# A change to a kernel

A Trainium2 kernel in Tile. Each change is traced through the code before it is run; then its result is given, and at the end why.

## The inputs

From the reference program:

~~~python
D_MODEL = 2048
BATCH = 1
SEQ = 1024
DEPTH = 1
HEAD_DIM = 64
N_Q_HEADS = D_MODEL // 128
N_KV_HEADS = 4
Q_PER_KV = N_Q_HEADS // N_KV_HEADS
ATTN_W = N_Q_HEADS * HEAD_DIM
KV_W = N_KV_HEADS * HEAD_DIM
WINDOW = 128
BLOCK = 128
SSM_W = D_MODEL // 2
GROUP = 16
N_GROUPS = SSM_W // GROUP
STATE = 64
IN_SIZES = (ATTN_W, KV_W, KV_W, ATTN_W, SSM_W, SSM_W, D_MODEL, D_MODEL)
IN_W = sum(IN_SIZES)
NORM_EPS = 1e-6
kernel_name = "hybrid_swa_sink_s5_gated_merge"
_drawn_inputs = setup_inputs
def setup_inputs(seed: int = 0) -> dict:
    key = jax.random.key(seed)
    ks = jax.random.split(key, 20)
    f32 = jnp.float32
    n = jnp.arange(STATE, dtype=f32)
    x = jax.random.normal(ks[0], (BATCH, SEQ, D_MODEL), f32)
    norm_w = 1.0 + 0.02 * jax.random.normal(ks[1], (D_MODEL,), f32)
    w_in = jax.random.normal(ks[2], (D_MODEL, IN_W), f32) * D_MODEL ** -0.5
    q_norm_w = 1.0 + 0.02 * jax.random.normal(ks[3], (HEAD_DIM,), f32)
    k_norm_w = 1.0 + 0.02 * jax.random.normal(ks[4], (HEAD_DIM,), f32)
    sinks = jax.random.normal(ks[5], (N_Q_HEADS,), f32)
    w_attn_proj = jax.random.normal(ks[6], (ATTN_W, D_MODEL), f32) * ATTN_W ** -0.5
    A_re = -0.5 + 0.01 * jax.random.normal(ks[7], (N_GROUPS, STATE), f32)
    A_im = math.pi * n[None, :] + 0.01 * jax.random.normal(ks[8], (N_GROUPS, STATE), f32)
    log_dt = jax.random.uniform(ks[9], (N_GROUPS,), f32, math.log(1e-3), math.log(1e-1))
    b_scale = (2.0 * GROUP) ** -0.5
    B_re = jax.random.normal(ks[10], (N_GROUPS, STATE, GROUP), f32) * b_scale
    B_im = jax.random.normal(ks[11], (N_GROUPS, STATE, GROUP), f32) * b_scale
    c_scale = (2.0 * STATE) ** -0.5
    C_re = jax.random.normal(ks[12], (N_GROUPS, GROUP, STATE), f32) * c_scale
    C_im = jax.random.normal(ks[13], (N_GROUPS, GROUP, STATE), f32) * c_scale
    D_skip = jax.random.normal(ks[14], (N_GROUPS, GROUP), f32)
    w_glu = jax.random.normal(ks[15], (SSM_W, 2 * SSM_W), f32) * SSM_W ** -0.5
    b_glu = 0.01 * jax.random.normal(ks[16], (2 * SSM_W,), f32)
    w_ssm_proj = jax.random.normal(ks[17], (SSM_W, D_MODEL), f32) * SSM_W ** -0.5
    w_out = jax.random.normal(ks[18], (D_MODEL, D_MODEL), f32) * D_MODEL ** -0.5
    return {"x": x, "norm_w": norm_w, "w_in": w_in, "q_norm_w": q_norm_w,
            "k_norm_w": k_norm_w, "sinks": sinks, "w_attn_proj": w_attn_proj,
            "A_re": A_re, "A_im": A_im, "log_dt": log_dt, "B_re": B_re, "B_im": B_im,
            "C_re": C_re, "C_im": C_im, "D_skip": D_skip, "w_glu": w_glu,
            "b_glu": b_glu, "w_ssm_proj": w_ssm_proj, "w_out": w_out}
def setup_inputs(seed=0):
    import zlib
    import numpy as np
    out = dict(_drawn_inputs(seed))
    spreads = {}
    factors = {'norm_w': 8.0,
     'q_norm_w': 8.0,
     'k_norm_w': 8.0,
     'sinks': 120.986,
     'A_re': 64.0,
     'A_im': 64.0,
     'log_dt': 64.0,
     'B_re': 64.0,
     'B_im': 64.0,
     'C_re': 64.0,
     'C_im': 64.0,
     'b_glu': 56.206}
    for name, (base, spread) in spreads.items():
        noise = np.random.default_rng([zlib.crc32(name.encode()), seed]).standard_normal(out[name].shape)
        drawn = base * np.exp(spread * noise) if base else spread * noise
        out[name] = __import__('jax').numpy.asarray(drawn.astype(out[name].dtype))
    for name, factor in factors.items():
        out[name] = (out[name] * factor).astype(out[name].dtype)
    return out
~~~

## The kernel

This version passes the check below. Parts that the changes do not touch are left out, as marked.

~~~python
import math
from contextlib import ExitStack
import numpy as np
import concourse.bass as bass
import concourse.tile as tile
from concourse import mybir
F32 = mybir.dt.float32
F32R = mybir.dt.float32r
I32 = mybir.dt.int32
U32 = mybir.dt.uint32
AF = mybir.ActivationFunctionType
ALU = mybir.AluOpType
AX = mybir.AxisListType
PSUM = bass.MemoryType.PSUM
DRAM = bass.MemoryType.DRAM
D = 2048
T = 1024
TH = 512
KT = 16
KC = 8
NG = 64
GB = 16
NCH = 128
NEG = -1e30
MAGIC = 12582912.0
RSQ = 1597463007.0
def _build(nc, tc, I, OUT, ctx):
    V, S, G, PE = nc.vector, nc.scalar, nc.gpsimd, nc.tensor
    cp = ctx.enter_context(tc.tile_pool(name="c", bufs=1))
    wp = ctx.enter_context(tc.tile_pool(name="w", bufs=2))
    hp = ctx.enter_context(tc.tile_pool(name="h", bufs=16))
    sp = ctx.enter_context(tc.tile_pool(name="s", bufs=3))
    pm = ctx.enter_context(tc.tile_pool(name="pm", bufs=3, space=PSUM))
    dp = ctx.enter_context(tc.tile_pool(name="d", bufs=1, space=DRAM))
# ... lines 35 to 43 stand in the diff
    def const(name, shape, pool=cp):
        t = pool.tile(list(shape), F32, name="c_" + name, bufs=1)
        nc.gpsimd.dma_start(t, I[name])
        return t
    nw = cp.tile([128, KT], F32, name="nw")
    nc.scalar.dma_start(nw, I["nw"])
    def load_const_r(name, shape):
        raw = sp.tile(list(shape), F32, tag="ev", name="cr_" + name)
        nc.gpsimd.dma_start(raw, I[name])
        t = atp.tile(list(shape), F32R, name="c_" + name, bufs=1)
        V.tensor_copy(t, raw)
        return t
    rstd = [cp.tile([128, TH], F32, name=f"rstd{h}") for h in range(2)]
    def split(src, hi, lo, src2=None):
        S.copy(hi, src)
        V.tensor_tensor(lo, src if src2 is None else src2, hi.bitcast(F32), op=ALU.subtract)
    def rsqrt(y, s, t):
        yi = y.bitcast(I32)
        V.tensor_scalar(yi, s.bitcast(I32), 1, None, op0=ALU.logical_shift_right)
        V.tensor_scalar(yi, yi, -1.0, RSQ, op0=ALU.mult, op1=ALU.add)
        for _ in range(3):
            V.tensor_tensor(t, y, y, op=ALU.mult)
            V.scalar_tensor_tensor(t, t, -0.5, s, op0=ALU.mult, op1=ALU.mult)
            V.scalar_tensor_tensor(y, t, 1.5, y, op0=ALU.add, op1=ALU.mult)
    def load_x(kt, h, tag="x", q=None):
        t = sp.tile([128, TH], F32, tag=tag, bufs=2 if tag == "x" else 3, name="x")
        (q or nc.sync).dma_start(t, I["xT"][kt, :, h * TH:(h + 1) * TH])
        return t
    def load_w(src, parts=1, hi=None, lo=None):
        raw = wp.tile([128, KC, 128], F32, tag="raw", name="wraw")
        if hi is None:
            hi = wp.tile([128, KC, 128], F32R, tag="whi", name="whi")
            lo = wp.tile([128, KC, 128], F32R, tag="wlo", name="wlo")
        for i in range(parts):
            k = slice(i * KC // parts, (i + 1) * KC // parts)
            nc.sync.dma_start(raw[:, k], src[:, k])
            split(raw[:, k], hi[:, k], lo[:, k])
        return hi, lo
    def proj(srcs, rh, rl, done=None):
        if done is not None:
            return done
        ps = pm.tile([128, TH], F32, tag="m", name="ps")
        last = len(srcs) * KC - 1
        for ci, src in enumerate(srcs):
            with tc.high_priority():
                hi, lo = load_w(src)
            for kk in range(KC):
                kt = ci * KC + kk
                PE.matmul(ps, hi[:, kk, :], rh[kt], start=(kt == 0), stop=False)
                PE.matmul(ps, hi[:, kk, :], rl[kt], start=False, stop=False)
            for kk in range(KC):
                kt = ci * KC + kk
                PE.matmul(ps, lo[:, kk, :], rh[kt], start=False, stop=(kt == last))
            yield
        return ps
    def win(n):
        return [I["w_in"][n, :, c * KC:(c + 1) * KC, :] for c in range(2)]
    def hT_tiles():
        return ([hp.tile([128, TH], F32R, tag="hh", name="hh") for _ in range(KT)],
                [hp.tile([128, TH], F32R, tag="hl", name="hl") for _ in range(KT)])
    def build_raw(h):
        hh, hl = [], []
        for kt in range(KT):
            x = load_x(kt, h, tag="ld" if kt % 2 else "x")
            a = hp.tile([128, TH], F32R, tag="hh", name="hh")
            b = hp.tile([128, TH], F32R, tag="hl", name="hl")
            S.activation(a, x, AF.Identity, scale=nw[:, kt:kt + 1])
            V.scalar_tensor_tensor(b, x, nw[:, kt:kt + 1], a.bitcast(F32), op0=ALU.mult, op1=ALU.subtract)
            hh.append(a)
            hl.append(b)
        return hh, hl
    def build_h(h):
        hh, hl = [], []
        for kt in range(KT):
            x = load_x(kt, h, tag="ld" if kt % 2 else "x")
            a = hp.tile([128, TH], F32R, tag="hh", name="hh")
            b = hp.tile([128, TH], F32R, tag="hl", name="hl")
            t = sp.tile([128, TH], F32, tag="ev", name="hn")
            V.scalar_tensor_tensor(t, x, nw[:, kt:kt + 1], rstd[h], op0=ALU.mult, op1=ALU.mult)
            split(t, a, b)
            hh.append(a)
            hl.append(b)
        return hh, hl
    def stats_close(h, acc, ps):
        PE.matmul(ps, onesD, acc, start=True, stop=True)
        s = sp.tile([128, TH], F32, tag="ev", name="ms")
        V.tensor_scalar(s, ps, 1e-6, None, op0=ALU.add)
        t = sp.tile([128, TH], F32, tag="ev", name="nt")
        rsqrt(rstd[h], s, t)
    def sigmoids(n0, dst, hh, hl, scale, a, b):
        for n in range(a, b):
            ps = yield from proj(win(n0 + n), hh, hl)
            sg = sp.tile([128, TH], F32, tag="ev", name="sg")
            V.tensor_tensor(sg, ps, scale, op=ALU.mult)
            S.activation(sg, sg, AF.Sigmoid)
            nc.gpsimd.dma_start(dst[n], sg)
    def gate(n0, dst, hh, hl, scale, by=None):
        for n in range(8):
            ps = yield from proj(win(n0 + n), hh, hl)
            sg = sp.tile([128, TH], F32, tag="ev", name="sg")
            x = sp.tile([128, TH], F32, tag="ev", name="gx")
            V.tensor_tensor(x, ps, scale, op=ALU.mult)
            S.activation(sg, x, AF.Sigmoid)
            V.tensor_tensor(sg, x, sg, op=ALU.mult)
            if by is not None:
                o = sp.tile([128, TH], F32, tag="ld", name="go")
                nc.sync.dma_start(o, by[n])
                V.tensor_tensor(sg, sg, o, op=ALU.mult)
            nc.gpsimd.dma_start(dst[n], sg)
    def uproj(h, hh, hl, done=(), early=0):
        for n in range(8):
            ps = yield from proj(win(12 + n), hh, hl, done[n] if n < len(done) else None)
            if n < early:
                raw = b0.tile([128, TH], F32, tag="x0", bufs=10, name="ur")
                S.copy(raw, ps)
                ps = raw
            ut = sp.tile([128, 8, 64], F32, tag="ev", name="ut")
            src = ps.rearrange("p (c j) -> p j c", j=8)
            V.tensor_tensor(ut, src, rstd[h].rearrange("p (c j) -> p j c", j=8), op=ALU.mult)
            nc.gpsimd.dma_start(UD[n, :, :, 64 * h:64 * h + 64].rearrange("j p c -> p j c"), ut)
    b0 = tc.alloc_tile_pool(name="b0", bufs=1)
# ... lines 165 to 180 left out
        a = hp.tile([128, TH], F32R, tag="hh", name="hh")
        b = hp.tile([128, TH], F32R, tag="hl", name="hl")
        S.activation(a, x, AF.Identity, scale=nw[:, kt:kt + 1])
# ... lines 184 to 187 left out
    def first(kt, n):
        hi, lo = w[n, kt // KC]
# ... lines 190 to 205 left out
    bg = const("bg", (128, 16))
    ps = p0.tile([128, TH], F32, tag="st", bufs=2, name="ps_st")
# ... lines 208 to 215 left out
                sq = sp.tile([128, TH], F32, tag="ev", name="sq")
# ... lines 217 to 219 left out
        ps = p0.tile([128, TH], F32, tag="st", bufs=2, name="ps_st")
        stats_close(1, acc, ps)
    KH, KL, VT, QS, RQ = [None] * 2, [None] * 2, [None] * 2, {}, {}
    def evac(ps, out, h):
        V.tensor_tensor(out, ps, rstd[h], op=ALU.mult)
    def squares(xn):
        sq = atp.tile([128, TH], F32, tag="wk", bufs=4, name="qsq")
        S.activation(sq, xn, AF.Square)
        a = atp.tile([128, TH], F32R, tag="wk", bufs=4, name="sqh")
        b = atp.tile([128, TH], F32R, tag="wk", bufs=4, name="sql")
        split(sq, a, b)
        return a, b
    def kvq(h, hh, hl):
        KH[h] = atp.tile([128, 4, TH], F32R, tag="kh", name="kh")
        KL[h] = atp.tile([128, 2, TH], F32R, tag="kl", name="kl")
        VT[h] = atp.tile([128, 4, 4, 128], F32R, tag="vt", name="vt")
        for p in range(2):
            ps = yield from proj(win(p), hh, hl)
# ... lines 238 to 240 left out
            pk = pa.tile([128, TH], F32, tag="aux", name="pk")
            PE.matmul(pk, blk, a, start=True, stop=False)
            PE.matmul(pk, blk, b, start=False, stop=True)
            s = sp.tile([128, TH], F32, tag="ev", name="ks")
            V.tensor_scalar(s, pk, 1e-6, None, op0=ALU.add)
            y = sp.tile([128, TH], F32, tag="ev", name="ky")
            t = sp.tile([128, TH], F32, tag="ev", name="kt")
            rsqrt(y, s, t)
            kk = atp.tile([128, TH], F32, tag="wk", bufs=4, name="kk")
            V.tensor_tensor(kk, kn, y, op=ALU.mult)
            V.tensor_scalar(kk, kk, kw[:, 0:1], None, op0=ALU.mult)
            e, o = KH[h][:, 2 * p, :], KH[h][:, 2 * p + 1, :]
            S.copy(e[0:64], kk[0:64])
            S.copy(e[64:128], kk[0:64])
            S.copy(o[64:128], kk[64:128])
            S.copy(o[0:64], kk[64:128])
            V.tensor_tensor(KL[h][0:64, p, :], kk[0:64], e[0:64].bitcast(F32), op=ALU.subtract)
            V.tensor_tensor(KL[h][64:128, p, :], kk[64:128], o[64:128].bitcast(F32), op=ALU.subtract)
        for p in range(2):
            ps = yield from proj(win(2 + p), hh, hl)
            vn = atp.tile([128, TH], F32, tag="wk", bufs=4, name="vn")
            evac(ps, vn, h)
            pv = pa.tile([128, 4, 128], F32, tag="aux", name="pvt")
            for b in range(4):
                PE.transpose(pv[:, b, :], vn[:, b * 128:(b + 1) * 128], ident)
            pv4 = pv.rearrange("t b (k d) -> t b k d", k=2)
            split(pv4, VT[h][:, :, 2 * p:2 * p + 2, 0:64], VT[h][:, :, 2 * p:2 * p + 2, 64:128])
        for p in range(2):
            for r in range(4):
                ps = yield from proj(win(4 + 4 * p + r), hh, hl)
# ... lines 271 to 273 left out
                if r == 0:
                    pq = pa.tile([128, TH], F32, tag="aux", name="pq")
                c0 = 128 - 2 * r
                PE.matmul(pq, sel[:, c0:c0 + 128], a, start=(r == 0), stop=False)
                PE.matmul(pq, sel[:, c0:c0 + 128], b, start=False, stop=(r == 3))
                e = atp.tile([128, TH], F32R, tag="qs", bufs=10, name="qe")
                o = atp.tile([128, TH], F32R, tag="qs", bufs=10, name="qo")
                S.activation(e[0:64], qn[0:64], AF.Identity, scale=w8[0:64, 0:1])
                S.activation(o[64:128], qn[64:128], AF.Identity, scale=w8[64:128, 0:1])
                V.scalar_tensor_tensor(e[64:128], qn[0:64], w8[0:64, 0:1], e[0:64].bitcast(F32),
                                       op0=ALU.mult, op1=ALU.subtract)
                V.scalar_tensor_tensor(o[0:64], qn[64:128], w8[64:128, 0:1], o[64:128].bitcast(F32),
                                       op0=ALU.mult, op1=ALU.subtract)
                QS[h, p, r, 0], QS[h, p, r, 1] = e, o
            sq = atp.tile([8, TH], F32, tag="rqs", bufs=1, name="rqs")
            S.copy(sq, pq[0:8])
            pt = pa.tile([128, 4, 128], F32, tag="aux", name="prq")
            for b in range(4):
                PE.transpose(pt[:, b, 0:8], sq[:, b * 128:(b + 1) * 128], ident[0:8, 0:8])
            s = atp.tile([128, 4, 8], F32, tag="rs", bufs=2, name="rs")
            V.tensor_scalar(s, pt[:, :, 0:8], 1e-6, None, op0=ALU.add)
            y = atp.tile([128, 4, 8], F32, tag="rq", bufs=4, name="rq")
            t = atp.tile([128, 4, 8], F32, tag="rt", bufs=2, name="rt")
            rsqrt(y, s, t)
            RQ[h, p] = y
    def attention(h):
        for p in range(2):
            for b in range(4):
                ao = atp.tile([128, 4, 128], F32, tag="ao", name="ao")
                for e in range(2):
                    yield from attention_block(h, p, b, e, ao)
                nc.gpsimd.dma_start(
                    AOD[h][4 * p:4 * p + 4, :, b * 128:(b + 1) * 128].rearrange("r c t -> c r t"), ao)
    def attention_block(h, p, b, e, ao):
        kv = 2 * p + e
        prev = (h, b - 1) if b else (h - 1, 3)
# ... lines 310 to 327 stand in the diff
        else:
            S.copy(sc, psc[:, :, 0:128])
        V.copy_predicated(sc, maskq.unsqueeze(1).to_broadcast([128, 4, 128]), psc[:, :, 128:256])
        m4 = atp.tile([128, 4], F32, tag="m4", name="m4")
        V.reduce_max(m4, sc, axis=AX.X)
        rq = RQ[h, p].rearrange("t b (r e) -> t b e r", e=2)[:, b, e, :]
        V.scalar_tensor_tensor(m4, m4, -1.0, rq, op0=ALU.mult, op1=ALU.mult)
        V.tensor_tensor(m4, m4, nsk[:, 4 * kv:4 * kv + 4], op=ALU.min)
        yield
        den = atp.tile([128, 4], F32, tag="den", name="den")
        es = atp.tile([128, 4], F32, tag="es", name="es")
        V.tensor_tensor(es, m4, sk[:, 4 * kv:4 * kv + 4], op=ALU.add)
        for r in range(4):
            S.activation(sc[:, r, :], sc[:, r, :], AF.Exp, bias=m4[:, r:r + 1],
                         scale=RQ[h, p][:, b, 2 * r + e:2 * r + e + 1], accum_out=den[:, r:r + 1])
        S.activation(es, es, AF.Exp)
        V.tensor_tensor(den, den, es, op=ALU.add)
        V.reciprocal(den, den)
        V.tensor_tensor(sc, sc, den.unsqueeze(2).to_broadcast([128, 4, 128]), op=ALU.mult)
        yield
        pt = pa.tile([128, 4, 128], F32, tag="pt", name="pt")
        for r in range(4):
            PE.transpose(pt[:, r, :], sc[:, r, :], ident)
        ph = atp.tile([128, 4, 128], F32R, tag="ph", bufs=1, name="ph")
        pl = atp.tile([128, 4, 128], F32R, tag="pl", bufs=1, name="pl")
        split(pt, ph, pl)
        parts = []
        for m, (hv, bv) in ((mct, (h, b)), (mpt, prev)):
# ... lines 356 to 358 left out
            a = atp.tile([128, 4, 128], F32R, tag="pa", bufs=2, name="pa")
            G.tensor_tensor(a, ph.bitcast(F32), mb, op=ALU.mult)
            c = atp.tile([128, 4, 128], F32R, tag="pb", bufs=2, name="pb")
            G.tensor_tensor(c, pl.bitcast(F32), mb, op=ALU.mult)
            parts.append((VT[hv][:, bv, kv, :], a, c))
        yield
        po = pa.tile([128, TH], F32, tag="pv", name="po")
        for n, (v, a, c) in enumerate(parts):
            PE.matmul(po, v, a, start=(n == 0), stop=False)
        for n, (v, a, c) in enumerate(parts):
            PE.matmul(po, v, c, start=False, stop=(n == len(parts) - 1))
        ol = atp.tile([64, TH], F32, tag="ol", bufs=1, name="ol")
        S.copy(ol, po[64:128])
        V.tensor_tensor(ao[z:z + 64], po[0:64].rearrange("d (r t) -> d r t", r=4),
                        ol.rearrange("d (r t) -> d r t", r=4), op=ALU.add)
        yield
    def ctable(bp, tt, eng, p1, p2, g0, ng):
        shp = [128, ng, 9, 16]
        ct = bp.tile([128, 8, 9, 16], F32, tag="ct", bufs=2, name="ct")
        u = bp.tile([128, 8, 9, 16], F32, tag="ctu", bufs=1, name="ctu")
        c1 = bp.tile([128, ng, 16], F32, tag="c1", bufs=2, name="c1")
        c2 = bp.tile([128, ng, 16], F32, tag="c2", bufs=2, name="c2")
        nc.sync.dma_start(c1, I["sC1"][:, g0:g0 + ng, :])
        nc.sync.dma_start(c2, I["sC2"][:, g0:g0 + ng, :])
        cb = lambda c: c.unsqueeze(2).to_broadcast(shp)
        pb = lambda q: q.rearrange("p k g -> p g k")[:, g0:g0 + ng, :].unsqueeze(3).to_broadcast(shp)
        tt(ct, cb(c1), pb(p1), ALU.mult, eng)
        tt(u, cb(c2), pb(p2), ALU.mult, eng)
        tt(ct, ct, u, ALU.add, eng)
        return ct
    def ssm_prep(bp, pp):
        def tl(shape, tag, bufs=1, dt=F32, name=None):
            return bp.tile(list(shape), dt, tag=tag, bufs=bufs, name=name or tag)
        def tt(o, a, b, op, eng=None):
            (eng or V).tensor_tensor(o, a, b, op=op)
        def ts(o, a, s1, s2=None, op0=ALU.mult, op1=ALU.add):
            if s2 is None:
# ... lines 396 to 400 left out
        mul, add, sub = ALU.mult, ALU.add, ALU.subtract
        N = 128
        tmp = tl((128, 16, N), "tmp")
        ar, ai, ld, t0, t1, t2, t3, dt, mag, th, sn, cs, z, cr, ci = (tmp[:, n, :] for n in range(15))
        for t, n in ((ar, "sAr"), (ai, "sAi"), (ld, "sLd")):
            nc.gpsimd.dma_start(t, I[n])
        b1, b2 = tl((128, NG, 16), "s1", name="b1"), tl((128, NG, 16), "ct", 2, name="b2")
        for t, n in ((b1, "sB1"), (b2, "sB2")):
            nc.gpsimd.dma_start(t, I[n])
# ... lines 410 to 463 left out
        V.tensor_scalar(k1, ti, 1, None, op0=ALU.bitwise_and)
# ... lines 465 to 467 left out
        V.tensor_scalar(k2, ti, 2, None, op0=ALU.bitwise_and)
# ... lines 469 to 471 left out
        V.tensor_scalar(ti, ti, 1, None, op0=ALU.add)
        V.tensor_scalar(k2, ti, 2, None, op0=ALU.bitwise_and)
# ... lines 474 to 476 left out
        pr, pi = tl((128, 9, N), "pr"), tl((128, 9, N), "pi")
# ... lines 478 to 528 left out
        al, be = tl((128, 9, NG), "al"), tl((128, 9, NG), "be")
# ... lines 530 to 547 left out
        for bt in range(4):
            ks = tl((16, GB, 8, 16), "ks")
            for q in range(GB // 8):
                g0 = bt * GB + q * 8
                ct = ctable(bp, tt, V, p1, p2, g0, 8)
                for qq in range(2):
                    pk = pp.tile([128, 4, 128], F32, tag="pa", bufs=2, name="pk")
# ... lines 555 to 564 left out
    def ssm(bp, pp):
        def tl(shape, tag, bufs=1, dt=F32, name=None):
            return bp.tile(list(shape), dt, tag=tag, bufs=bufs, name=name or tag)
# ... lines 568 to 576 left out
        mul, add, sub = ALU.mult, ALU.add, ALU.subtract
        p1, p2, al, be = (tl((128, 9, NG), n) for n in ("p1", "p2", "al", "be"))
        for n, t in enumerate((p1, p2, al, be)):
            nc.sync.dma_start(t, PTD[n])
        for bt in range(4):
            gs = bt * GB
            uq = tl((128, GB, NCH), "uq", 2)
# ... lines 584 to 586 left out
            X = tl((128, GB, NCH + 1), "X", 2)
            V.memset(X[:, :, 0:1], 0.0)
            for q in range(2):
                g0 = gs + q * 8
                w = [tl((128, 8, 64), n, 1) for n in ("pwr", "pwi", "bre", "bim")]
                for n in range(2):
                    for j in range(8):
                        nc.sync.dma_start(w[n][16 * j:16 * j + 16],
                                          PWD[n, 7 - j, g0:g0 + 8, :].unsqueeze(0).to_broadcast([16, 8, 64]))
                for n, nm in ((2, "sBrT"), (3, "sBiT")):
                    nc.sync.dma_start(w[n], I[nm][:, g0:g0 + 8, :])
                bm = tl((128, 8, 2, 64), "bm", 1)
                u = tl((128, 8, 64), "bmu", 1)
                tt(bm[:, :, 0, :], w[0], w[2], mul, G)
                tt(u, w[1], w[3], mul, G)
                tt(bm[:, :, 0, :], bm[:, :, 0, :], u, sub, G)
                tt(bm[:, :, 1, :], w[0], w[3], mul, G)
                tt(u, w[1], w[2], mul, G)
                tt(bm[:, :, 1, :], bm[:, :, 1, :], u, add, G)
                for qq in range(2):
                    px = pp.tile([128, 4, 128], F32, tag="pa", bufs=2, name="px")
                    for g in range(4):
                        gg = qq * 4 + g
                        PE.matmul(px[:, g, :], bm[:, gg, :, :].rearrange("p a b -> p (a b)"),
                                  uq[:, q * 8 + gg, :], start=True, stop=True)
                    S.copy(X[:, q * 8 + qq * 4:q * 8 + qq * 4 + 4, 1:NCH + 1], px)
                yield
            X4 = X[:, :, 1:NCH + 1].rearrange("p g (s k) -> p g s k", k=8)
# ... lines 615 to 627 left out
            for k in range(1, 8):
                bc = lambda x: x[:, 1, gs:gs + GB].unsqueeze(2).to_broadcast([128, GB, 16])
                step(X4[:, :, :, k], X4[:, :, :, k - 1], bc(al), bc(be), (GB, 16))
                yield
            for s in range(1, 16):
                step(X4[:, :, s, 7], X4[:, :, s - 1, 7], al[:, 8, gs:gs + GB], be[:, 8, gs:gs + GB], (GB,))
                if s % 4 == 3:
                    yield
            for q in range(2):
                shp = [128, 8, 15, 7]
                gl = slice(q * 8, q * 8 + 8)
                bc = lambda x: x.rearrange("p k g -> p g k")[:, gs + q * 8:gs + q * 8 + 8, 1:8] \
                    .unsqueeze(2).to_broadcast(shp)
                step(X4[:, gl, 1:16, 0:7], X4[:, gl, 0:15, 7:8].to_broadcast(shp), bc(al), bc(be), shp[1:])
                yield
            tz = tl((128, GB, 128), "tz", 1)
            for j in range(8):
                nc.sync.dma_start(tz[16 * j:16 * j + 16], KD[:, gs:gs + GB, 128 - 16 * j:256 - 16 * j])
            for q in range(2):
                ct = ctable(bp, tt, G, p1, p2, gs + q * 8, 8)
                yt = tl((128, 8, NCH), "yt", 1)
                for qq in range(2):
                    py = pp.tile([128, 4, 128], F32, tag="pb", bufs=2, name="py")
                    for g in range(4):
                        gg = q * 8 + qq * 4 + g
                        PE.matmul(py[:, g, :], tz[:, gg, :], uq[:, gg, :], start=True, stop=False)
                        PE.matmul(py[:, g, :],
                                  ct[:, qq * 4 + g, 1:9, :].rearrange("p k h -> p (k h)"),
                                  X[:, gg, 0:NCH], start=False, stop=True)
# ... lines 657 to 742 stand in the diff
            s[1] += s[2]
            while s[1] >= 1:
                s[1] -= 1
                if next(s[0], sides) is sides:
                    sides.remove(s)
                    break
    def spawn(gen, rate):
        sides.append([gen, 0.0, rate])
    def drain():
        for s in list(sides):
            for _ in s[0]:
                pass
        sides.clear()
    def drive(gen):
        while True:
            try:
                next(gen)
            except StopIteration as e:
                return e.value
            pull()
    spawn(stats1(), 1.0)
    spawn(ssm_prep(b0, p0), 1.0)
    drive(uproj(0, hh0, hl0, done, 4))
    drive(gate(20, ZD[0], hh0, hl0, rstd[0]))
    drain()
    p0.release()
    b0.release()
    atp = tc.alloc_tile_pool(name="at", bufs=2)
    pa = tc.alloc_tile_pool(name="pa", bufs=1, space=PSUM)
# ... lines 772 to 774 left out
    nc.gpsimd.dma_start(maskq, I["maskq"])
    qw = const("qw", (128, 1), atp)
    kw = const("kw", (128, 1), atp)
    sk = const("sk", (128, 16), atp)
    blk = load_const_r("blk", (128, 128))
    sel = load_const_r("sel", (128, 256))
    w8 = atp.tile([128, 1], F32, name="w8", bufs=1)
    V.tensor_scalar(w8, qw, 0.125, None, op0=ALU.mult)
    nsk = atp.tile([128, 16], F32, name="nsk", bufs=1)
    V.tensor_scalar(nsk, sk, -1.0, None, op0=ALU.mult)
    drive(kvq(0, hh0, hl0))
    spawn(attention(0), 2.2)
    hh, hl = build_raw(1)
    drive(uproj(1, hh, hl))
    drive(kvq(1, hh, hl))
# ... lines 790 to 819 stand in the diff
    f = np.float32
    off = np.cumsum([0, 1024, 256, 256, 1024, 1024, 1024, 2048, 2048])
    ar = np.arange
    heads = [4 * (2 * p + e) + r for p in range(2) for r in range(4) for e in range(2)]
    hc = np.concatenate([ar(64 * h, 64 * h + 64) for h in heads])
    uc = ar(1024).reshape(8, 8, 16).transpose(0, 2, 1).reshape(-1)
    cols = np.concatenate([off[1] + ar(256), off[2] + ar(256), off[0] + hc, off[4] + uc,
                           off[5] + ar(1024), off[3] + hc, off[6] + ar(2048), off[7] + ar(2048)])
    def tiles(w):
        k, n = w.shape
        return cc(w.reshape(k // 128, 128, n // 128, 128).transpose(2, 1, 0, 3))
    o = {}
    o["xT"] = cc(A["x"][0].T).reshape(KT, 128, T)
    o["w_in"] = tiles(A["w_in"][:, cols])
    o["w_attn"] = tiles(A["w_attn_proj"][hc])
    o["w_glu"] = tiles(A["w_glu"])
    o["w_ssm"] = tiles(A["w_ssm_proj"])
    o["w_out"] = tiles(A["w_out"])
# ... lines 838 to 841 left out
    o["bg"] = cc(A["b_glu"].reshape(16, 128).T)
# ... lines 843 to 863 left out
def _program(shapes):
    import concourse.bacc as bacc
    nc = bacc.Bacc("TRN2", target_bir_lowering=False, num_devices=1)
    I = {n: nc.dram_tensor(n, s, mybir.dt.from_np(d), kind="ExternalInput").ap() for n, (s, d) in shapes.items()}
    out = nc.dram_tensor("out", (KT, 128, T), F32, kind="ExternalOutput").ap()
    with tile.TileContext(nc, schedule_with_timeline_sim=True) as tc, ExitStack() as ctx:
        _build(nc, tc, I, out, ctx)
    nc.compile()
    return nc
def kernel(**inputs):
    from concourse.bass_utils import run_bass_kernel_spmd
# ... lines 875 to 879 left out
~~~

## The check

Each version is built for the chip and then run in the instruction-level simulator with its race detector on. The run must end, and the outputs must be finite and agree with the reference within bounds. A version can fail by a data race, a semaphore race, a deadlock, NaN or inf, wrong values, a read of memory that it has not written, or a refusal by the build. The simulator fills memory that was never written with NaN and refuses most reads of bytes that still belong to an earlier tile. Tile gives a tile its slot at its first write; tiles of one tag take their slots in the order in which the code first writes them, while other ready work may be reordered; a deadlock over slots is found when the kernel is built.

## Change 1, to the kernel above

~~~diff
--- before.py
+++ after.py
@@ -35,9 +35,15 @@
     AOD = [dp.tile([8, 128, TH], F32, name=f"aod{h}") for h in range(2)]
     AGD = [dp.tile([8, 128, TH], F32, name=f"agd{h}") for h in range(2)]
     ZD = [dp.tile([8, 128, TH], F32, name=f"zd{h}") for h in range(2)]
-    GD = dp.tile([16, 128, TH], F32, name="gd")
+    GD = [dp.tile([16, 128, TH], F32, name=f"gd{h}") for h in range(2)]
+    GSD = [dp.tile([16, 128, TH], F32, name=f"gsd{h}") for h in range(2)]
+    PD = [dp.tile([16, 128, TH], F32, name=f"pd{h}") for h in range(2)]
+    SD = [dp.tile([8, 128, TH], F32, name=f"sd{h}") for h in range(2)]
+    MD = [dp.tile([16, 128, TH], F32, name=f"md{h}") for h in range(2)]
+    CBD = {n: dp.tile([4, k, 128, TH], F32, name="cb" + n) for n, k in (("y", 4), ("a", 4), ("s", 4), ("m", 8))}
+    QD = [dp.tile([8, 128, TH], F32, name=f"qd{n}") for n in range(3)]
     UD = dp.tile([8, 8, 128, NCH], F32, name="ud")
-    YD = dp.tile([NG * 16, 8, NCH], F32, name="yd")
+    YD = dp.tile([2, NG * 16, 8, 64], F32, name="yd")
     PWD = dp.tile([2, 8, NG, 64], F32, name="pwd")
     PTD = dp.tile([4, 128, 9, NG], F32, name="ptd")
     KD = dp.tile([16, NG, 256], F32, name="kd")
@@ -310,18 +316,18 @@
         first = prev[0] < 0
         psc = pa.tile([128, 4, 256], F32, tag="sc", name="psc")
         z = 64 * e
+        spans = [(slice(0, 256), h, slice((b - 1) * 128, (b + 1) * 128))] if b else [(slice(128, 256), h, slice(0, 128))]
+        if not b and not first:
+            spans.append((slice(0, 128), prev[0], slice(384, 512)))
+        qb = [QS[h, p, r, e][:, b * 128:(b + 1) * 128] for r in range(4)]
         for r in range(4):
-            q = QS[h, p, r, e]
-            qb = q[:, b * 128:(b + 1) * 128]
-            if b:
-                spans = [(psc[:, r, :], h, slice((b - 1) * 128, (b + 1) * 128))]
-            else:
-                spans = [(psc[:, r, 128:256], h, slice(0, 128))]
-                if not first:
-                    spans.append((psc[:, r, 0:128], prev[0], slice(384, 512)))
-            for out, hk, ks in spans:
-                PE.matmul(out, qb, KH[hk][:, kv, ks], start=True, stop=False)
-                PE.matmul(out, qb[z:z + 64], KL[hk][z:z + 64, p, ks], start=False, stop=True)
+            for n, (cs, hk, ks) in enumerate(spans):
+                PE.matmul(psc[:, r, cs], qb[r], KH[hk][:, kv, ks], start=(r % 2 == 0 and n == 0), stop=False,
+                          skip_group_check=True)
+        for r in range(4):
+            for n, (cs, hk, ks) in enumerate(spans):
+                PE.matmul(psc[:, r, cs], qb[r][z:z + 64], KL[hk][z:z + 64, p, ks], start=False,
+                          stop=(r % 2 == 1 and n == len(spans) - 1), skip_group_check=True)
         sc = atp.tile([128, 4, 128], F32, tag="scs", name="scs")
         if first:
             V.memset(sc, NEG)
@@ -657,86 +663,278 @@
                     S.activation(yt[:, qq * 4:qq * 4 + 4, :], py, AF.Gelu_apprx_tanh)
                 g0 = gs + q * 8
                 for i in range(8):
-                    nc.sync.dma_start(YD[g0 * 16:(g0 + 8) * 16, i, :].rearrange("(g h) c -> h g c", h=16),
-                                      yt[16 * i:16 * i + 16])
+                    for s in range(2):
+                        nc.sync.dma_start(YD[s, g0 * 16:(g0 + 8) * 16, i, :].rearrange("(g h) c -> h g c", h=16),
+                                          yt[16 * i:16 * i + 16, :, 64 * s:64 * s + 64])
                 yield
-    def g2(name):
-        return gp.tile([128, TH], F32R, tag="g", name=name)
-    def a_tile(h, n, ah, al):
-        o = sp.tile([128, TH], F32, tag="ld", name="ao")
-        nc.sync.dma_start(o, AGD[h][n])
-        if h:
-            w = sp.tile([128, TH], F32, tag="ld", name="ag")
-            nc.sync.dma_start(w, AOD[h][n])
-            V.tensor_tensor(o, o, w, op=ALU.mult)
-        a, b = g2("ah"), g2("al")
-        split(o, a, b)
-        ah.append(a)
-        al.append(b)
-    def y_tile(h, n, yh, yl):
-        y = sp.tile([128, 8, 64], F32, tag="ld", name="y")
-        nc.sync.dma_start(y, YD[n * 128:(n + 1) * 128, :, 64 * h:64 * h + 64])
-        a, b = g2("yh"), g2("yl")
-        S.copy(a.rearrange("p (c i) -> p i c", i=8), y)
-        V.tensor_tensor(b.rearrange("p (c i) -> p i c", i=8), y,
-                        a.bitcast(F32).rearrange("p (c i) -> p i c", i=8), op=ALU.subtract)
-        yh.append(a)
-        yl.append(b)
-    def tail(h, gp, hh, hl, ah, al):
-        part, yh, yl = [], [], []
-        for n in range(16):
-            if h:
-                ps = yield from proj(win(36 + n), hh, hl)
-                sg = sp.tile([128, TH], F32, tag="ev", name="sga")
-                S.activation(sg, ps, AF.Sigmoid)
+    ADD, SUB, MUL = ALU.add, ALU.subtract, ALU.mult
+    IN_G = {4: (1, 6, 2), 8: (1, 5, 4)}
+    def unit(q, nk):
+        p, t = (gp, "g") if q in IN_G[nk] else (hp, "h")
+        return tuple(p.tile([128, TH], F32R, tag=t + x, name=f"q{q}{x}") for x in "hl")
+    def load_ops(ops, src, nk, order):
+        for q in order:
+            ops[q] = []
+            for k in range(nk):
+                t = sp.tile([128, TH], F32, tag="ld", name="op")
+                nc.sync.dma_start(t, src(q, k))
+                a, b = unit(q, nk)
+                split(t, a, b)
+                ops[q].append((a, b))
+                if k % 2:
+                    yield
+    def sums(b11, b12, b21, b22, dst, k, tile):
+        d1, t2, d7, d4 = (tile(n) for n in ("d1", "t2", "d7", "d4"))
+        G.tensor_tensor(d1, b11, b12, op=SUB)
+        G.tensor_tensor(t2, d1, b22, op=ADD)
+        V.tensor_tensor(d7, b12, b22, op=SUB)
+        V.tensor_tensor(d4, b21, t2, op=SUB)
+        for n, t in enumerate((d1, t2, d7, d4)):
+            nc.sync.dma_start(dst[n, k], t)
+    def combos(B, dst, nk):
+        ct = lambda n: cbp.tile([128, TH], F32, tag="cb", bufs=5, name="cb_" + n)
+        for k in range(nk):
+            b = [ct("b") for _ in range(4)]
+            for n, t in enumerate(b):
+                nc.sync.dma_start(t, B(n // 2, n % 2, k))
+            b11, b12, b21, b22 = b
+            d7 = ct("d7")
+            V.tensor_tensor(d7, b12, b22, op=SUB)
+            G.tensor_tensor(b12, b11, b12, op=SUB)
+            G.tensor_tensor(b22, b12, b22, op=ADD)
+            V.tensor_tensor(b21, b21, b22, op=SUB)
+            for n, t in enumerate((b12, b22, d7, b21)):
+                nc.sync.dma_start(dst[n, k], t)
+            yield
+    def source(B, dst):
+        at = {1: (0, 0), 2: (1, 0), 3: (1, 1)}
+        cn = {5: 0, 6: 1, 7: 2, 4: 3}
+        return lambda q, k: B(*at[q], k) if q in at else dst[cn[q], k]
+    ring = [0, 0]
+    def wring():
+        ring[0] += 1
+        p = cbp if ring[0] % 3 == 0 else wp
+        return [p.tile([128, KC, 128], F32R, tag=t, bufs=1 if p is cbp else 2, name=t) for t in ("whi", "wlo")]
+    def rring(src):
+        ring[1] += 1
+        p = cbp if ring[1] % 2 == 0 else wp
+        t = p.tile([128, KC, 128], F32, tag="raw", bufs=2, name="wraw")
+        nc.sync.dma_start(t, src)
+        return t
+    def wsum():
+        return cbp.tile([128, KC, 128], F32, tag="ws", bufs=2, name="ws")
+    def wsplit(src, n=KC):
+        hi, lo = wring()
+        split(src, hi[:, 0:n], lo[:, 0:n])
+        return hi, lo
+    def wadd(o, a, b):
+        G.tensor_tensor(o, a, b, op=ADD)
+    def product(ps, w, c0, rhs, first=True, last=True):
+        hi, lo = w
+        n = len(rhs)
+        for k, (rh, rl) in enumerate(rhs):
+            PE.matmul(ps, hi[:, c0 + k, :], rh, start=(first and k == 0), stop=False, skip_group_check=True)
+            PE.matmul(ps, hi[:, c0 + k, :], rl, start=False, stop=False, skip_group_check=True)
+        for k, (rh, rl) in enumerate(rhs):
+            PE.matmul(ps, lo[:, c0 + k, :], rh, start=False, stop=(last and k == n - 1), skip_group_check=True)
+    def bank(n):
+        p, t = ((pm, "m"), (p3, "n"))[n]
+        return p.tile([128, TH], F32, tag=t, name="ps" + t)
+    def pt(name):
+        return cbp.tile([128, TH], F32, tag="pr", bufs=4, name=name)
+    def et(name):
+        return sp.tile([128, TH], F32, tag="ev", name=name)
+    def ld(src, name):
+        t = sp.tile([128, TH], F32, tag="ld", name=name)
+        nc.sync.dma_start(t, src)
+        return t
+    def four(w, na, nb, ops, use):
+        with tc.high_priority():
+            ra, rb = rring(w[na]), rring(w[nb])
+            w1, w2 = wsum(), wsum()
+            t1 = wsplit(ra)
+        x = bank(0)
+        product(x, t1, 0, ops[1])
+        a = pt("qa")
+        S.copy(a, x)
+        yield
+        with tc.high_priority():
+            wadd(w1[:, 4:8], rb[:, 0:4], rb[:, 4:8])
+            wadd(w1[:, 0:4], ra[:, 0:4], w1[:, 4:8])
+            t2 = wsplit(w1)
+        y = bank(1)
+        product(y, t2, 0, ops[6])
+        b = pt("qb")
+        V.tensor_tensor(b, a, y, op=SUB)
+        yield
+        product(x, t1, 4, ops[2], first=False)
+        use("11", x, None, None)
+        yield
+        y = bank(1)
+        product(y, t2, 4, ops[5])
+        e = pt("qe")
+        V.tensor_tensor(e, y, b, op=ADD)
+        yield
+        with tc.high_priority():
+            wadd(w2[:, 0:4], ra[:, 0:4], rb[:, 0:4])
+            wadd(w2[:, 4:8], ra[:, 4:8], w1[:, 0:4])
+            t3 = wsplit(w2)
+        z = bank(0)
+        product(z, t3, 0, ops[7])
+        use("22", z, SUB, e)
+        yield
+        y = bank(1)
+        product(y, t3, 4, ops[3])
+        use("12", y, ADD, e)
+        yield
+        with tc.high_priority():
+            t4 = wsplit(rb[:, 4:8], 4)
+        product(z, t4, 0, ops[4], first=False)
+        use("21", z, SUB, b)
+        yield
+    def glu(j, ops):
+        got = {}
+        def use(at, ps, op, other):
+            h = int(at[1]) - 1
+            if at[0] == "2":
+                t = gp.tile([128, TH], F32, tag="mt", bufs=4, name="sgb")
+                V.tensor_tensor(t, ps, other, op=op)
+                S.activation(t, t, AF.Sigmoid, bias=bg[:, 8 + j:9 + j])
             else:
-                sg = sp.tile([128, TH], F32, tag="x", bufs=2, name="sga")
-                nc.sync.dma_start(sg, GD[n])
-            ps = yield from proj([I["w_attn"][n]], ah, al)
-            t = gp.tile([128, TH], F32, tag="g", name="part")
-            V.tensor_tensor(t, ps, sg, op=ALU.mult)
-            part.append(t)
-            if n >= 8:
-                y_tile(h, n - 8, yh, yl)
-        sh, sl = [], []
-        for n in range(8):
-            ps = yield from proj([I["w_glu"][8 + n]], yh, yl)
-            sg = sp.tile([128, TH], F32, tag="ev", name="sgb")
-            S.activation(sg, ps, AF.Sigmoid, bias=bg[:, 8 + n:9 + n])
-            ps = yield from proj([I["w_glu"][n]], yh, yl)
-            V.scalar_tensor_tensor(sg, ps, bg[:, n:n + 1], sg, op0=ALU.add, op1=ALU.mult)
-            z = sp.tile([128, TH], F32, tag="ld", name="z")
-            nc.sync.dma_start(z, ZD[h][n])
-            V.tensor_tensor(sg, sg, z, op=ALU.mult)
-            a, b = g2("sh"), g2("sl")
-            split(sg, a, b)
-            sh.append(a)
-            sl.append(b)
-        mh, ml = [], []
-        for n in range(16):
-            ps = yield from proj(win(52 + n), hh, hl)
-            sg = sp.tile([128, TH], F32, tag="ev", name="sgs")
-            if h:
-                S.activation(sg, ps, AF.Sigmoid)
+                t = gp.tile([128, TH], F32, tag="mt", bufs=4, name="ga")
+                if op is None:
+                    S.activation(t, ps, AF.Identity, bias=bg[:, j:j + 1])
+                else:
+                    V.scalar_tensor_tensor(t, ps, bg[:, j:j + 1], other, op0=ADD, op1=op)
+            got[at] = t
+            if len(got) >= 2 and ("1" + at[1]) in got and ("2" + at[1]) in got:
+                g, s = got["1" + at[1]], got["2" + at[1]]
+                z = ld(ZD[h][j], "z")
+                V.tensor_tensor(g, g, s, op=MUL)
+                o = et("s")
+                G.tensor_tensor(o.rearrange("p (c i) -> p i c", i=8), g.rearrange("p (i c) -> p i c", i=8),
+                                z.rearrange("p (c i) -> p i c", i=8), op=MUL)
+                nc.sync.dma_start(SD[h][j], o)
+        yield from four(I["w_glu"], j, 8 + j, ops, use)
+    def att_out(j, ops):
+        def use(at, ps, op, other):
+            h, n = int(at[1]) - 1, j + 8 * (int(at[0]) - 1)
+            g = ld(GD[h][n], "sga")
+            if op is not None:
+                t = et("ya")
+                V.tensor_tensor(t, ps, other, op=op)
+                G.tensor_tensor(t, t, g, op=MUL)
             else:
-                V.tensor_tensor(sg, ps, rstd[0], op=ALU.mult)
-                S.activation(sg, sg, AF.Sigmoid)
-            ps = yield from proj([I["w_ssm"][n]], sh, sl)
-            V.tensor_tensor(sg, ps, sg, op=ALU.mult)
-            V.tensor_tensor(sg, sg, part[n], op=ALU.add)
-            a, b = g2("mh"), g2("ml")
-            split(sg, a, b)
-            mh.append(a)
-            ml.append(b)
-        return mh, ml
-    def outp(h, mh, ml, ahead=None):
-        for n in range(16):
-            if ahead and 4 <= n < 12:
-                a_tile(1, n - 4, *ahead)
-            ps = yield from proj([I["w_out"][n, :, c * KC:(c + 1) * KC, :] for c in range(2)], mh, ml)
-            x = load_x(n, h, tag="ld")
-            V.tensor_tensor(x, ps, x, op=ALU.add)
-            nc.sync.dma_start(OUT[n, :, h * TH:(h + 1) * TH], x)
+                t = et("ya")
+                V.tensor_tensor(t, ps, g, op=MUL)
+            nc.sync.dma_start(PD[h][n], t)
+        yield from four(I["w_attn"], j, 8 + j, ops, use)
+    def ssm_out(j, ops):
+        got = {}
+        def use(at, ps, op, other):
+            h, n = int(at[1]) - 1, j + 8 * (int(at[0]) - 1)
+            g = ld(GSD[h][n], "sgs")
+            t = gp.tile([128, TH], F32, tag="mt", bufs=4, name="mt")
+            if op is not None:
+                V.tensor_tensor(t, ps, other, op=op)
+                V.tensor_tensor(t, t, g, op=MUL)
+            else:
+                V.tensor_tensor(t, ps, g, op=MUL)
+            p = ld(PD[h][n], "pa")
+            G.tensor_tensor(t, t, p, op=ADD)
+            got[at] = t
+            if at != "12":
+                nc.sync.dma_start(MD[h][n], t)
+            if len(got) == 4:
+                d7 = et("d7")
+                m11, m12, m21, m22 = (got[k] for k in ("11", "12", "21", "22"))
+                V.tensor_tensor(d7, m12, m22, op=SUB)
+                G.tensor_tensor(m12, m11, m12, op=SUB)
+                G.tensor_tensor(m22, m12, m22, op=ADD)
+                V.tensor_tensor(m21, m21, m22, op=SUB)
+                for i, v in enumerate((m12, m22, d7, m21)):
+                    nc.sync.dma_start(CBD["m"][i, j], v)
+        yield from four(I["w_ssm"], j, 8 + j, ops, use)
+    def wout(n, c):
+        return I["w_out"][n, :, c * KC:(c + 1) * KC, :]
+    def finish_out(ps, op, other, n, h):
+        x = ld(I["xT"][n, :, h * TH:(h + 1) * TH], "x")
+        if op is not None:
+            t = et("o")
+            V.tensor_tensor(t, ps, other, op=op)
+            G.tensor_tensor(x, t, x, op=ADD)
+        else:
+            V.tensor_tensor(x, ps, x, op=ADD)
+        nc.sync.dma_start(OUT[n, :, h * TH:(h + 1) * TH], x)
+    def out1(ops):
+        for i in range(0, 8, 2):
+            xs, w2 = [], []
+            for j in (i, i + 1):
+                with tc.high_priority():
+                    t = wsplit(rring(wout(j, 0)))
+                x = bank(0)
+                product(x, t, 0, ops[1])
+                a = pt("qa")
+                S.copy(a, x)
+                nc.sync.dma_start(QD[0][j], a)
+                xs.append(x)
+                yield
+            for j, x in zip((i, i + 1), xs):
+                with tc.high_priority():
+                    t = wsplit(rring(wout(j, 1)))
+                product(x, t, 0, ops[2], first=False)
+                finish_out(x, None, None, j, 0)
+                yield
+    def out2(ops):
+        for j in range(8):
+            a = ld(QD[0][j], "qa")
+            with tc.high_priority():
+                r1, r2, r3 = rring(wout(8 + j, 0)), rring(wout(8 + j, 1)), rring(wout(j, 0))
+                w1, w2 = wsum(), wsum()
+                wadd(w1, r1, r2)
+                wadd(w2, r3, w1)
+                t = wsplit(w2)
+            y = bank(1)
+            product(y, t, 0, ops[6])
+            b = pt("qb")
+            V.tensor_tensor(b, a, y, op=SUB)
+            nc.sync.dma_start(QD[1][j], b)
+            yield
+            with tc.high_priority():
+                t = wsplit(w1)
+            y = bank(1)
+            product(y, t, 0, ops[5])
+            e = pt("qe")
+            V.tensor_tensor(e, y, b, op=ADD)
+            nc.sync.dma_start(QD[2][j], e)
+            yield
+    def out3(ops):
+        for j in range(8):
+            e = ld(QD[2][j], "qe")
+            with tc.high_priority():
+                r1, r2 = rring(wout(j, 0)), rring(wout(8 + j, 0))
+                w1, w2 = wsum(), wsum()
+                wadd(w1, r1, r2)
+                r3, r4 = rring(wout(8 + j, 1)), rring(wout(j, 1))
+                t = wsplit(w1)
+            z = bank(0)
+            product(z, t, 0, ops[7])
+            finish_out(z, SUB, e, 8 + j, 1)
+            yield
+            with tc.high_priority():
+                wadd(w2, r3, r4)
+                wadd(w2, w2, w1)
+                t = wsplit(w2)
+            y = bank(1)
+            product(y, t, 0, ops[3])
+            finish_out(y, ADD, e, j, 1)
+            yield
+            with tc.high_priority():
+                t = wsplit(r3)
+            b = ld(QD[1][j], "qb")
+            product(z, t, 0, ops[4], first=False)
+            finish_out(z, SUB, b, 8 + j, 0)
+            yield
     sides = []
     def pull():
         for s in list(sides):
@@ -790,30 +988,58 @@
     drain()
     spawn(attention(1), 2.2)
     drive(gate(20, ZD[1], hh, hl, rstd[1]))
-    drive(gate(28, AGD[1], hh, hl, rstd[1]))
+    drive(sigmoids(36, GD[1], hh, hl, rstd[1], 0, 8))
     drain()
     pa.release()
     atp.release()
-    hh, hl = build_raw(0)
     bp = tc.alloc_tile_pool(name="b", bufs=1)
     pp = tc.alloc_tile_pool(name="pp", bufs=1, space=PSUM)
-    spawn(ssm(bp, pp), 1.8)
+    spawn(ssm(bp, pp), 0.8)
+    drive(sigmoids(36, GD[1], hh, hl, rstd[1], 8, 16))
+    drive(gate(28, AGD[1], hh, hl, rstd[1], AOD[1]))
+    drive(sigmoids(52, GSD[1], hh, hl, rstd[1], 0, 16))
+    hh, hl = build_raw(0)
     drive(gate(28, AGD[0], hh, hl, rstd[0], AOD[0]))
-    drive(sigmoids(36, GD, hh, hl, rstd[0], 0, 12))
+    drive(sigmoids(36, GD[0], hh, hl, rstd[0], 0, 16))
     drain()
     pp.release()
     bp.release()
-    gp = ctx.enter_context(tc.tile_pool(name="g", bufs=49))
-    ah, al = [], []
-    for n in range(8):
-        a_tile(0, n, ah, al)
-    drive(sigmoids(36, GD, hh, hl, rstd[0], 12, 16))
-    mh, ml = drive(tail(0, gp, hh, hl, ah, al))
-    hh, hl = build_h(1)
-    ah, al = [], []
-    drive(outp(0, mh, ml, (ah, al)))
-    mh, ml = drive(tail(1, gp, hh, hl, ah, al))
-    drive(outp(1, mh, ml))
+    cbp = ctx.enter_context(tc.tile_pool(name="cb", bufs=1))
+    gp = ctx.enter_context(tc.tile_pool(name="g", bufs=12))
+    p3 = ctx.enter_context(tc.tile_pool(name="p3", bufs=5, space=PSUM))
+    By = lambda i, h, k: YD[h, (4 * i + k) * 128:(4 * i + k + 1) * 128].rearrange("p i c -> p (i c)")
+    Ba = lambda i, h, k: AGD[h][4 * i + k]
+    Bs = lambda i, h, k: SD[h][4 * i + k]
+    Bm = lambda i, h, k: MD[h][8 * i + k]
+    ORDER = (1, 6, 2, 5, 7, 3, 4)
+    oy, oa, os_, om = {}, {}, {}, {}
+    spawn(combos(By, CBD["y"], 4), 0.5)
+    drive(sigmoids(52, GSD[0], hh, hl, rstd[0], 0, 8))
+    drain()
+    spawn(load_ops(oy, source(By, CBD["y"]), 4, ORDER), 0.5)
+    spawn(combos(Ba, CBD["a"], 4), 0.3)
+    drive(sigmoids(52, GSD[0], hh, hl, rstd[0], 8, 16))
+    drain()
+    def stage(f, ops, nxt=None):
+        for j in range(8):
+            if j == 7 and nxt is not None:
+                spawn(nxt, 2.0)
+            drive(f(j, ops))
+    stage(glu, oy, load_ops(oa, source(Ba, CBD["a"]), 4, ORDER))
+    drain()
+    spawn(combos(Bs, CBD["s"], 4), 0.2)
+    stage(att_out, oa, load_ops(os_, source(Bs, CBD["s"]), 4, ORDER))
+    drain()
+    sm = source(Bm, CBD["m"])
+    stage(ssm_out, os_, load_ops(om, sm, 8, (1, 2)))
+    drain()
+    spawn(load_ops(om, sm, 8, (6, 5)), 0.5)
+    drive(out1(om))
+    drain()
+    spawn(load_ops(om, sm, 8, (7, 3, 4)), 0.8)
+    drive(out2(om))
+    drain()
+    drive(out3(om))
 def _layout(inputs):
     A = {k: np.asarray(v) for k, v in inputs.items()}
     cc = np.ascontiguousarray
~~~

### Trace

1. The diff, hunk by hunk.
- DRAM: `GD` becomes a list; `GSD`, `PD`, `SD`, `MD`, `CBD`, `QD` are new; `YD` becomes `[2, 1024, 8, 64]`.
- `attention_block`: start/stop flags on `psc` (two banks) change, and all KH products now precede the KL ones.
- `ssm`: the `YD` stores are split by token half.
- `tail`, `outp` and helpers are replaced by `combos`, `load_ops`, `four`, `glu`, `att_out`, `ssm_out`, `out1`..`out3`, over tags `gh/gl`, `hh/hl`, `cb`, `raw`, `whi/wlo`, `ws`, `pr`, `mt`, `ev`, `ld`, and banks `m` (3) and `n` (5).
- Driver: new order of gates, `spawn` calls and stages.

2. Does the new flag pattern lose a sum in `psc`? A row r is 256 fp32 = 1 KiB, so r=0,1 share one bank and r=2,3 the next. `start` is set at r=0 and r=2, n=0 only. The Trainium skill's PSUM page says such a matmul clears the bits of the bank in the written quadrants, and later ones overwrite where bits are clear. r=1 and the second span therefore overwrite on first touch, then KL adds. M is 128, so all quadrants match. With `first`, columns 0:128 are unwritten, and `sc` comes from `memset`, with the predicated copy reading 128:256. Sound.

3. Is the seven-product algebra right? With A11,A12 in `ra`, A21,A22 in `rb`: S=A21+A22, `w1`=(A11+S, S), `w2`=(A11+A21, A12+A11+S). Operands: d1=B11-B12, t2=d1+B22, d7=B12-B22, d4=B21-t2.
- b = A11B11-(A11+S)t2; e = S·d1+b = A11(B12-B22)-S·B22.
- C22 = P7-e = A21B12+A22B22. C12 = P3+e = A11B12+A12B22.
- C21 = P7+A22·d4-b = A21B11+A22B21.
All three close. `cn` maps 5,6,7,4 to stores 0,1,2,3, matching the order `(b12, b22, d7, b21)`. In `combos`, d7 reads `b12` before the overwrite.

4. Does reading `z` in `use("22", ...)` and then adding with `first=False` break it? The tile stays live and no start touches its bank in between, so the bits remain set. The PSUM page allows a synchronised read mid-group. `x` is handled the same way. Banks: 3 + 5 = 8.

5. Space, since gp grows many tags. Old `gp`: 49 × 2 KiB = 98 KiB. New: `gh`,`gl` 24 × 2 = 48, `mt` 8; `cbp`: `cb` 10, `raw` 8, `whi/wlo` 8, `ws` 8, `pr` 8 = 42. Sum 98 KiB, or 100352 bytes, equal to the old figure. The other live pools keep their tags, so the total does not move.

6. Slot order in the weight rings. Call 1 takes wp, wp, cbp, wp for t1..t4; t4 reuses t1's slot, and `product(x, t1, 4, ops[2])` precedes it. Call 2 takes wp, cbp, wp, wp, each behind finished uses. Call 3 takes cbp, wp, wp, cbp. `pr`: a, b, e in 4 slots; before the next e the old b has had its last read, at `use("21")`. `ws` w1' follows every read of w1. In `out3`, e stays in `ld` for two yields: e, x, x fill three slots, and b comes after e's last read. `mt` in `glu` and `ssm_out` holds four. None waits on a later use.

7. Slots of operand units, nk=4: q 1,6,2 fill 12 in gp; 5,7,3,4 fill 16 in hp. During `sigmoids(52, GSD[0], ..., 8, 16)` there are 16 pulls at 0.5, so steps 7 and 8 of `load_ops(oy)` want hp while n=15 still reads `hh`. The blocked splits hold `ld` tiles, but n=15 uses `ev`, weights and a bank, none of them behind `ld`. It proceeds and frees the slot.

8. Handover glu to att_out. `spawn(nxt, 2.0)` at j=7: `drive` runs one step, then `pull` runs two side steps, which is four k, one q. The order 1,6,2,5,7,3,4 follows `four`'s use, so each slot is already past its last read. Sources: `AGD` and `CBD["a"]` are complete by the earlier `drain()`.

9. Handover att_out to ssm_out. `SD` was completed in glu. `combos(Bs)` at 0.2 has four k steps, at pulls 5, 10, 15, 20; j=7 begins after pull 49. `CBD["s"]` is written before it is read.

10. Handover ssm_out to out1: `stage(ssm_out, os_, load_ops(om, sm, 8, (1, 2)))`. Here the source is `MD`, which ssm_out itself writes. Are the last rows there yet? `Bm(i,h,k)` is `MD[h][8*i+k]`, so q=1 reads `MD[0][0..7]`. At j=7:
- `four` step 1 (P1), yield, pull: load_ops runs k=0,1 then k=2,3.
- step 2 (P6), yield, pull: k=4,5 then k=6,7. The last issues `nc.sync.dma_start(t, src(q, k))` on `MD[0][7]`.
- step 3: `use("11", x, None, None)` computes n=7 and only now issues `dma_start(MD[h][n], t)` to `MD[0][7]`.
The load stands earlier in the code than the sole write. Dependencies follow code order, so the write becomes a write-after-read and is held behind the load. No schedule repairs it.

11. Does q=2 suffer too? It reads `MD[0][8+k]`: k=0..3 after step 3, k=4..7 after step 4. `MD[0][15]` is written by `use("21")` in step 7. A second early read. Earlier k were filled by j=0..6.

12. What do those bytes hold? `MD` is `dp.tile(..., name=f"md{h}")` with bufs=1 and its own name; nothing else writes slice 7 first. They are fill bytes, NaN. The load is followed by `split`, on ScalarE and VectorE, and by `product(x, t, 0, ops[1])` in `out1`.

13. Other new operands: the GpSimd operations read only SBUF tiles, never PSUM. `YD` halves of 64 columns match the `64 * s` slices of `yt`. `AOD[1]` is complete before `gate(28, AGD[1], ..., AOD[1])` because of the drain.

14. Weighing: the algebra, banks, slots and space hold. The early load of `MD[0][7]` and `MD[0][15]` is certain on every schedule. It is a never-written read whose visible form should be the NaN fill meeting the first operation or the output; a report as an unwritten read is the near alternative.

Verdict before the run: it produces NaN or inf (chance of passing: 4 in 100).

### Result

The version deadlocked.

~~~text
DeadlockException: Deadlock detected!
Tile q3h_18896 (needed by I-18898, InstTensorCopy from kernel.py::64) is waiting for a slot of tag 'hh' of pool 'h' (bufs=16); all of that tag's slots are held by q6h_18004, q6h_18010, q6h_18084, q6h_18090, q6h_18164, q6h_18170, q6h_18244, q6h_18250, q7h_18652, q7h_18658, q7h_18708, q7h_18714, q7h_18752, q7h_18758, q7h_18808, q7h_18814.
Tile op_18944 (needed by I-18945, InstDMACopy from kernel.py::680) is waiting for a slot of tag 'ld' of pool 's' (bufs=3); all of that tag's slots are held by op_18894, op_18900, op_18938.
Tile whi_19339 (needed by I-19341, InstTensorCopy from kernel.py::64) is waiting for a slot of tag 'whi' (without tag= or offset=, a tile's tag is its name) of pool 'cb' (bufs=1); all of that tag's slots are held by whi_19194.
Tile wraw_19456 (needed by I-19457, InstDMACopy from kernel.py::722) is waiting for a slot of tag 'raw' of pool 'w' (bufs=2); all of that tag's slots are held by wraw_19335, wraw_19449.
Tile psn_19198 (needed by I-19199, InstMatmult from kernel.py::736) is waiting for a slot of tag 'n' of pool 'p3' (bufs=5); all of that tag's slots are held by psn_18966, psn_19010, psn_19066, psn_19098, psn_19154.
Tile ws_19453 (needed by I-19455, InstTensorTensor from kernel.py::731) is waiting for a slot of tag 'ws' (without tag= or offset=, a tile's tag is its name) of pool 'cb' (bufs=2); all of that tag's slots are held by ws_19332, ws_19333.
Tile wraw_19572 (needed by I-19573, InstDMACopy from kernel.py::722) is waiting for a slot of tag 'raw' of pool 'cb' (bufs=2); all of that tag's slots are held by wraw_19451, wraw_19458.
Tile whi_19376 (needed by I-19378, InstTensorCopy from kernel.py::64) is waiting for a slot of tag 'whi' (without tag= or offset=, a tile's tag is its name) of pool 'w' (bufs=2); all of that tag's slots are held by whi_19250, whi_19294.
If the tiles on a line above must be live at the same time, raise bufs= for their tag or give some of them another tag.
[cut]
~~~

## Trying a fix

Message line 1: `q3h` waits for an `hh` slot while eight `q6h` and eight `q7h` hold all 16. Line 2: three `op` tiles hold `ld`. At rate 0.8, q=7 takes four side steps, so q=3 begins at pull 7, inside `out2` j=3. `ops[6]` is last read at j=7. The loaded q=3 tiles cannot be split, so j=4's `a = ld(QD[0][j])`, behind them in `ld`, never gets a slot; `b`, the products and the `q6h` releases stop. The spawn of `(7, 3, 4)` set it off. The message is cut. One repair is to load q=3 and q=4 after `out2`; q=4 also needs q=5's `gh` slots. A second slip, which steps 10 and 11 found, loads `MD` rows before they are written; it is mended too.

~~~diff
--- before.py
+++ after.py
@@ -1032,11 +1032,13 @@
     drain()
     sm = source(Bm, CBD["m"])
-    stage(ssm_out, os_, load_ops(om, sm, 8, (1, 2)))
+    stage(ssm_out, os_)
+    spawn(load_ops(om, sm, 8, (1, 2)), 1.0)
     drain()
     spawn(load_ops(om, sm, 8, (6, 5)), 0.5)
     drive(out1(om))
     drain()
-    spawn(load_ops(om, sm, 8, (7, 3, 4)), 0.8)
+    spawn(load_ops(om, sm, 8, (7,)), 0.8)
     drive(out2(om))
+    spawn(load_ops(om, sm, 8, (3, 4)), 1.0)
     drain()
     drive(out3(om))
~~~

During `out2`, q=7 takes only q=2's freed slots. q=3 and q=4 follow the last reads of q=6 and q=5, and the existing `drain()` completes them before `out3`. In `out1`, q=5 needs q=1's slots first at pull 14, after their last product. The `MD` loads now follow every store. No tile or byte is added. The remaining risk is a numerical or race fault that the deadlock hid, since no version has yet reached the simulator. Chance of passing: 82 in 100.

The patched version passed the check.

The pass confirms that loading q=3 and q=4 after `out2` removes the deadlock, and nothing was run on a chip. The patch cures the fault. It gives up the operand loads beside `out2` for q=3 and q=4, and beside `ssm_out` for all of q=1 and q=2, though rows k=0..6 were safe there. The `MD` hunk was not tested alone. "no version has yet reached the simulator" is too wide: the kernel before the change passed.

## Why change 1 failed

By the check's rule, tiles of one tag are first written in code order. So once waiting loads of a prefetch hold every slot of their staging tag, the release that they wait for must not itself need a later tile of that tag. Before the change, `outp` also loaded through `ld` beside its own work, but its 32 `mh`/`ml` tiles and 16 `ah`/`al` tiles fitted the 49 slots of `g`, so no load had to wait for `outp` to end.

The second fault has its own rule: dependencies follow code order, so a load that stands before the only write of its bytes is never made to wait for that write.

On a chip. The build stops while the instructions are being ordered, so no program exists and nothing reaches a chip.

The trace in hindsight. Step 6 went wrong. It ended "None waits on a later use" after following `ld` only through `out3`, alone; no step ran `out2` together with the operand loads spawned beside it. Step 7 asked this kind of question, but only beside `sigmoids`, which uses `ev` and no `ld`. The printed `IN_G[8]`, the rate 0.8 and the shared `ld` tag were enough to ask it for `out2`.

Steps 10 and 11 describe a real second fault in code order. The NaN outcome of step 12 was never run, since the build stopped first and the patched version no longer has the early loads. Step 14's statement that the slots hold was false, and the verdict missed the deadlock.

To carry over. When a prefetch generator shares a staging tag with the stage it runs beside, find the pull at which its destination slots run out, then check whether the waiting loads can fill the staging tag while the stage still needs it before the last read that frees them.
